# A change to a kernel

A Trainium2 kernel in raw Bass. Each change is traced through the code before it is run; then its result is given, and at the end why.

## The inputs

From the reference program:

~~~python
D_MODEL = 1024
BATCH = 1
SEQ = 512
DEPTH = 2
N_META = 16
MLA_HEADS = 8
Q_LORA = 384
KV_LORA = 256
QK_NOPE = 64
QK_ROPE = 32
V_HEAD = 64
ROPE_THETA = 10000.0
Q_BLOCK = 128
HG_HEADS = 4
HG_KDIM = 128
HG_VDIM = 128
HG_CHUNK = 64
D_FF = 2816
EPS = 1e-6
NEG_BIG = -1e30
F_MIN = 1e-20
MLA_WIDTH = MLA_HEADS * V_HEAD
HG_FWIDTH = HG_HEADS * HG_KDIM
HG_WIDTH = HG_HEADS * HG_VDIM
IN_SPLITS = (Q_LORA, KV_LORA, QK_ROPE, HG_FWIDTH, HG_FWIDTH, HG_WIDTH, HG_WIDTH, D_MODEL, D_MODEL)
D_IN = sum(IN_SPLITS)
DEPTH_2 = 1
SSM_WIDTH = D_MODEL // 2
SSM_GROUP = 16
SSM_GROUPS = SSM_WIDTH // SSM_GROUP
SSM_STATE = 64
N_HEADS = 8
HEAD_DIM = 64
ATTN_WIDTH = N_HEADS * HEAD_DIM
KV_DIM = HEAD_DIM
IDX_HEADS = 4
IDX_DIM = 64
INDEX_TOPK = 256
N_BRANCH = 2
D_FF_2 = -(-8 * D_MODEL // (3 * 256)) * 256
RMS_EPS = 1e-6
DT_MIN = 1e-3
DT_MAX = 1e-1
IN_SIZES = (SSM_WIDTH, ATTN_WIDTH, KV_DIM, KV_DIM, IDX_HEADS * IDX_DIM, IDX_DIM, IDX_HEADS, N_BRANCH * D_MODEL)
def setup_inputs(seed=0):
    out = dict(first_inputs(seed))
    for name, value in second_inputs(seed + 1).items():
        if name != "x":
            out[name + "_2"] = value
    return out
def setup_inputs(seed=0):
    import zlib
    import numpy as np
    out = dict(_drawn_inputs(seed))
    spreads = {}
    factors = {'ffn1_norm': 3.308,
     'mix_norm': 3.058,
     'q_norm': 8.0,
     'kv_norm': 8.0,
     'hg_lb_raw': 2.827,
     'hg_norm': 4.759,
     'ffn2_norm': 3.972,
     'norm1_g_2': 4.723,
     'A_re_2': 64.0,
     'A_im_2': 36.392,
     'log_dt_2': 36.976,
     'B_re_2': 51.296,
     'B_im_2': 51.168,
     'C_re_2': 51.352,
     'C_im_2': 51.816,
     'b_glu_2': 44.317,
     'q_norm_g_2': 8.0,
     'k_norm_g_2': 8.0,
     'idx_k_norm_g_2': 7.672,
     'norm2_g_2': 3.569}
    for name, (base, spread) in spreads.items():
        noise = np.random.default_rng([zlib.crc32(name.encode()), seed]).standard_normal(out[name].shape)
        drawn = base * np.exp(spread * noise) if base else spread * noise
        out[name] = __import__('jax').numpy.asarray(drawn.astype(out[name].dtype))
    for name, factor in factors.items():
        out[name] = (out[name] * factor).astype(out[name].dtype)
    return out
~~~

## The kernel

This version passes the check below. Parts that the changes do not touch are left out, as marked.

~~~python
from contextlib import ExitStack
import itertools
import numpy as np
import concourse.bass as bass
from concourse import mybir
F32 = mybir.dt.float32
F32R = mybir.dt.float32r
I32 = mybir.dt.int32
ALU = mybir.AluOpType
ACT = mybir.ActivationFunctionType
AX = mybir.AxisListType.X
P = 128
D = 1024
KD = D // P
# ... lines 15 to 21 left out
KQ, KKV = QLORA // P, KVLORA // P
# ... lines 23 to 25 left out
FT = DFF // P
SEGS = (8, 8, 6)
GRP, STATE, PCH = 32, 64, 16
# ... lines 29 to 39 left out
assert len(DOWNS) == W_PAIRS and sum(DOWNS) == 4 * KD
W_KT = [KD] * (2 * PLAIN) + [x for nd in DOWNS for x in [KD, KD] + [BLOCK] * nd] + [W_TAIL] * KD
W_UNITS = len(W_KT)
# ... lines 43 to 45 left out
U_C = U_F1 + W_UNITS
U_UQ = U_C + KQ + KKV + 1
U_UKV = U_UQ + 6
U_HG = U_UKV + 8
U_GATE = U_HG + 16
U_PROJ = U_GATE + 16
# ... lines 52 to 55 left out
assert LAYER % 4 == 0 and B2 % 4 == 0
# ... lines 57 to 62 left out
FFN_KT = [kt for nf in SEGS for kt in [KD] * (2 * nf) + [nf] * KD]
# ... lines 64 to 66 left out
assert len(KT1[0]) == LAYER
LEVELS = 5 + 4 * 8
SPL, PAIRS = 4, 2
# ... lines 70 to 100 left out
def build(nc, a, out):
    with ExitStack() as ctx:
# ... lines 103 to 110 left out
        xh = at("xh", [P, KD, T1], F32R)
        xl = at("xl", [P, KD, T1], F32R)
# ... lines 113 to 115 left out
        wl = at("wl", [P, SPL, KD * P], F32R, wo_)
        wh = at("wh", [P, SPL, KD * P], F32R)
# ... lines 118 to 148 left out
        R = at("R", [P, 13120])
# ... lines 150 to 153 left out
        mh = at("mh", [P, KD, T1], F32R, orr)
        ml = at("ml", [P, KD, T1], F32R, orr + KD * T1 * 4)
# ... lines 156 to 163 left out
        aux = ctx.enter_context(nc.psum_tensor("aux", [P, 4, 512], F32))
        aux45, aux67 = aux[:, 0:2, :], aux[:, 2:4, :]
        sb = [pair[i][:, 1, :] for i in range(2)]
        bank = [aux45[:, 0, :], aux45[:, 1, :], aux67[:, 0, :], aux67[:, 1, :]]
# ... lines 168 to 170 left out
        S = {n: ctx.enter_context(nc.semaphore(n)) for n in ("apart warm s5v_in gate_sig gates_in split_hi split_done gemm_done evacuated norm_act x_ready ss_done rms_done rstd_ok "
                  "w_prod w_own w_p1 w_read w_gate w_up w_free w_sum w_hi w_lo w_x w_t w_thi w_tlo silu_done a_done ahi_done a_ready sig_done m_done mhi_done m_ready ones_in consts_in params_in sq_in sq_sum "
                  "dve_step act_step cur_ok rot_done rope_ready rope_copied vt_done vt_copied "
# ... lines 174 to 193 left out
        def tm(i, n=T1):
            return tmp[:, i * T1:i * T1 + n]
        GS, US, A32, SG, SQ, SQA = range(6)
        SQ2 = (SQ, GS)
        ROPED = (SQ, SQA, A32)
        HSQ, HRMS = (SQ, SQA, SG, US), GS
# ... lines 200 to 207 left out
        rstd_q = R[:, 11008:11008 + T1]
# ... lines 209 to 271 left out
        class Plan:
            def __init__(self, steps, slices, units):
                self.slices, self.units = slices, units
                self.tiles = [(k, kt, kk) for k, kt in units for kk in range(kt)]
                self.parts, self.done, at = [], [], 0
                for n in range(steps):
                    self.parts.append([])
                    self.done.append([])
                    for x in slices(n):
                        self.parts[-1].append(self.tiles[at:at + x])
                        self.done[-1].append([units.index((k, kt)) for k, kt, kk in self.tiles[at:at + x] if kk == kt - 1])
                        at += x
                assert at == len(self.tiles), (at, len(self.tiles))
            def ends(self, n, slot):
                return self.done[n][slot]
        class PlanHG(Plan):
            def __init__(self, steps, pattern, whole, silu, sig, f):
                self.silu, self.sig, self.f = silu, sig, f
# ... lines 290 to 297 stand in the diff
        KI, VW, K2, U0, Q0 = 2, 3, 4, 5, 9
        EARLY = 2
        LATE = EARLY + 7
        MORE2 = [(U_GATE2 + g, KD) for g in range(LATE, 16)] + [(U_GLU + j, 4) for j in range(4)] + [(U_PROJ2 + m, 4) for m in range(KD - 2)]
        GELU_AT, GLU_AT, HT_AT = 9, 13, 20
        def slices2(n):
            if n == 0:
                return 8, 3
            if n < 8:
                return 2, 2
            if n < 10:
                return 2, 1
            if n == 10:
                return 6, 3
# ... lines 312 to 321 left out
        class Attn:
            def __init__(self, tt, name, sets, first=0):
                self.tt, self.first, self.groups = tt, first, len(tt) - first
# ... lines 325 to 328 left out
                for s in ("s_done max_done p_done pt_done pt_copied pv_done rinv_ok out_ok" + (" mt_done mt_copied pm_done" if self.meta else "")).split():
                    self.sem[s] = ctx.enter_context(nc.semaphore(f"{name}_{s}"))
                self.chunks = []
                for step in range(self.n):
                    i = first + step // HEADS
                    self.chunks.append([c for c in range(i + 1) if tt[c][1] == 128 or i == 0])
            def at(self, n):
                return self.first + n // HEADS, n % HEADS
# ... lines 337 to 349 left out
        def rounds_until(A, n):
            return n + 1 + sum(1 for i in range(A.groups) if HEADS * i + HEADS < n)
# ... lines 352 to 357 left out
        def _(sp):
            def load(l, k, src, kt, i=0):
                sp.wait_ge(S["gemm_done"], U(l, k, i) + 1)
                apart(sp)
                sp.dma_start(raw[:, k % SPL, 0:kt * P].rearrange("p (k m) -> p k m", k=kt), src).then_inc(raw_loaded[k % SPL], 16)
            def cols(w, l, k0, kt, c0):
                if l is None:
                    v = w[k0 * P:(k0 + kt) * P, :].rearrange("(k p) m -> p k m", p=P)
                    return v[:, :, bass.ds(c0, P)]
                v = w[:, k0 * P:(k0 + kt) * P, :].rearrange("l (k p) m -> l p k m", p=P)
# ... lines 368 to 405 left out
            def tiles(l, ub, w, n, kt, c0=0):
                with sp.Fori(0, n // 4) as i:
                    for j in range(4):
                        load(l, ub + j, cols(w, l, 0, kt, c0 + j * P + i * (4 * P)), kt, i)
            for l in range(DEPTH):
                ffn_w(l, U_F1, a["ffn1_w_gu"], a["ffn1_w_gu"], a["ffn1_w_down"], DFF, l == 0)
                for j in range(KQ + KKV):
                    load(l, U_C + j, cols(a["w_in"], l, 0, KD, j * P), KD)
                load(l, U_C + 5, cols(a["w_kpe"], l, 0, KD, 0), KD)
                for j in range(6):
                    load(l, U_UQ + j, cols(a["w_uq"], l, 0, KQ, j * P), KQ)
# ... lines 417 to 422 left out
                tiles(l, U_GATE, a["w_in"], 2 * KD, KD, h0 + 2048)
# ... lines 424 to 436 left out
        def _(pool):
            pool.sem_inc(S["gemm_done"], SPL)
            pool.sem_inc(S["evacuated"], PAIRS)
            pool.sem_inc(S["w_prod"], 5)
            pool.sem_inc(S["w_free"], 1)
            def split(l, k, kt, i=0, kp=None):
                kp = kt if kp is None else kp
                pool.wait_ge(S["split_hi"], U(l, k, i) + 1)
                for k0 in range(0, kt, kp):
                    n = slice(k0 * P, (k0 + kp) * P)
                    ins = nc.gpsimd.tensor_tensor(wl[:, k % SPL, n], raw[:, k % SPL, n], wh[:, k % SPL, n].bitcast(F32), ALU.subtract)
# ... lines 448 to 452 left out
            def split_half(l, k, i):
                s = k % SPL
                pool.wait_ge(S["split_hi"], U(l, k, i) + 1)
                nc.gpsimd.tensor_tensor(wl[:, s, HK4:2 * HK4], raw[:, s, HK4:2 * HK4], wh[:, s, HK4:2 * HK4].bitcast(F32),
# ... lines 457 to 473 left out
            def ffn(l, ub, beside):
                k = ub
                for g, nf in enumerate(SEGS):
                    if g == len(SEGS) - 1:
                        for j in range(2 * nf):
                            split(l, k + j, KD)
                            next(beside, None)
# ... lines 481 to 484 left out
            for l in range(DEPTH):
                ffn_w(l, U_F1, 2 * l)
                for j in range(6):
                    split(l, U_C + j, KD)
                for j in range(6):
                    split(l, U_UQ + j, KQ)
                run(l, U_UKV, [KKV] * 4, 2)
                run(l, U_HG, [KD] * 4, 4)
                run(l, U_GATE, [KD] * 4, 4, 2)
# ... lines 494 to 498 left out
            def tables(b):
                if b == 0:
                    pool.wait_ge(S["coef_ok"], 1)
                for tab, na, nb, xr, xi, kn in ((WW[b % 2], 0, 1, Dr, Di, CH), (EE[b % 2], 2, 3, Cr, Ci, CH + 1)):
                    if b >= 2:
                        pool.wait_ge(S["mk_done" if kn == CH else "y_done"], b - 1)
                    for g0, n in ((0, 8),) if kn == CH else ((0, 4), (4, 4)):
                        sh = [P, n, kn, PCH]
                        gs = slice(8 * b + g0, 8 * b + g0 + n)
                        part, t = tab[:, g0:g0 + n], bt[:, 0:n * kn * PCH].rearrange("p (g k c) -> p g k c", g=n, k=kn)
# ... lines 509 to 511 left out
                        pstep(nc.gpsimd.tensor_tensor(part, PT[:, na, gs, 0:kn].unsqueeze(3).broadcast_to(sh),
                                                      xr[:, gs, :].unsqueeze(2).broadcast_to(sh), ALU.mult))
                        yield
                        add = nc.gpsimd.tensor_tensor(part, part, t, ALU.add)
# ... lines 516 to 525 left out
            for _ in tab[0]:
                pass
            def more(b, n):
                for _ in range(n):
                    next(tab[b], None)
# ... lines 531 to 535 left out
                split(None, U_GATE2 + g, KD, kp=2)
                if g < 3:
                    more(2, 1)
            more(2, 3)
            split(None, U_GATE2 + EARLY + 3, KD, kp=2)
            more(2, 4)
            split(None, U_GATE2 + EARLY + 4, KD, kp=2)
            more(3, 9)
            assert tabs[0] == 8
            for g in range(EARLY + 5, 16):
                split(None, U_GATE2 + g, KD, kp=2)
            run(None, U_GLU, [4] * 4, 1, 2)
            run(None, U_PROJ2, [4] * 4, 4, 2)
            run(None, U_WO2, [KD] * 4, 2, 2)
# ... lines 550 to 566 stand in the diff
                    if 2 * th == SEQ:
                        return nc.tensor.matmul(pp[:, 0, :], wk, x[:, kk, t0:t0 + SEQ], start=first, stop=last)
                    for h in range(2):
                        mm = nc.tensor.matmul(pp[:, h, 0:th], wk, x[:, kk, t0 + h * th:t0 + (h + 1) * th], start=first, stop=last)
                    return mm
                if whole and ready is None:
                    for n in range(3):
                        if n == 1 and inside is not None:
                            inside()
                        for kk in part:
                            mm = term(kk, n)
                else:
                    for kk in part:
                        if whole and kk == kt - 1:
                            for x in range(kk):
                                term(x, 2)
                        if ready is not None:
                            pe.wait_ge(*ready(kk))
# ... lines 585 to 593 stand in the diff
                if t == KD:
                    pe.wait_ge(S["sq_sum"], KD)
                else:
                    pe.wait_ge(S["x_ready"], t)
                for h in range(2):
                    mm = nc.tensor.matmul(pa[:, h, 0:T // 2], ones, tm(sq)[:, h * (T // 2):(h + 1) * (T // 2)],
                                          start=True, stop=True)
                mm.then_inc(S["ss_done"], 1)
            def norm_sum_2(pa, sq, last):
                for n, x in enumerate((sq, last)):
                    pe.wait_ge(*((S["sq_ok"], KD - 1), (S["sq_act"], KD))[n])
                    for h in range(2):
                        mm = nc.tensor.matmul(pa[:, h, 0:th], ones, tm(x)[:, h * th:(h + 1) * th], start=(n == 0), stop=(n == 1))
                mm.then_inc(S["ss_done"], 1)
            def turn(l, k, n, i, fs, th, xs, a0, nd=2, own=None):
# ... lines 609 to 612 left out
                def tokens(k0, half):
                    return [lambda kk, x=x: x[:, k0 + kk, rows[half]] for x in (xh, xl)]
# ... lines 615 to 623 left out
                up, gate = (wh[:, s, :], wl[:, s, :]), (wh[:, s1, :], wl[:, s1, :])
# ... lines 625 to 641 left out
                if nd:
                    gemm(l, k + 2, BLOCK, xs, th, i, ready=lambda kk: (S["a_ready"], a0))
# ... lines 644 to 653 left out
                if nd > 1:
                    gemm(l, k + 3, BLOCK, xs, th, i)
            def ffn_w(l, ub, fi, x0, T, nrm, fs):
                th = T // 2
                first = nrm == KD
                for j in range(2 * PLAIN):
                    gemm(l, ub + j, KD, (xh, xl), th,
                         ready=(lambda kk: (S["x_ready"], x0 + kk + 1)) if j == 0 else None,
                         sums=((norm_sum, (nrm, T)),) if j == 0 and not first else None,
                         inside=(lambda: norm_sum(nrm, T)) if j == 1 and first else None)
# ... lines 664 to 673 left out
                for part in (range(W_TAIL - 1), (W_TAIL - 1,)):
                    for j in range(2):
                        for kk in part:
                            if j == 0:
                                pe.wait_ge(S["a_ready"], fi * FT + 4 * BLOCK + kk + 1)
                            gemm(l, k + j, W_TAIL, (ah, al), th, part=(kk,))
                for j in range(2, KD):
                    gemm(l, k + j, W_TAIL, (ah, al), th)
            def ffn(l, ub, fi, x0, T, nrm):
                th = T // 2
                k, f0 = ub, 0
                for g, nf in enumerate(SEGS):
                    peel = 0
                    if g == 0:
                        peel = 1
                        for j in range(4 * peel):
                            gemm(l, k + j, KD, (xh, xl), th,
                                 ready=(lambda kk: (S["x_ready"], x0 + kk + 1)) if j == 0 else None,
                                 sums=((norm_sum, (nrm, T)),) if j == 0 else None)
                    with pe.Fori(0, nf // 2 - peel) as i:
                        for j in range(4):
                            gemm(l, k + 4 * peel + j, KD, (xh, xl), th, i)
                    k += 2 * nf
                    with pe.Fori(0, KD // 4) as i:
                        for j in range(4):
                            gemm(l, k + j, nf, (ah, al), th, i,
                                 ready=(lambda kk, f0=f0: (S["a_ready"], fi * FT + f0 + kk + 1)) if j == 0 else None)
                    k += KD
                    f0 += nf
            def proj(l, ub, y, th, yr, t0=0):
                with pe.Fori(0, KD // 4) as i:
# ... lines 705 to 716 stand in the diff
                tt, sm = A.tt, A.sem
                ctr = {"r": 0}
                def scores(n):
                    i, h = A.at(n)
                    st, sz = tt[i]
                    K = st + sz
                    wide = K > 512
                    held = len(A.sets)
                    if n >= held:
                        pe.wait_ge(sm["p_done"], n - held + 1)
                        if A.last(n - 2):
                            pe.wait_ge(sm["mt_copied"], A.at(n - 2)[0])
                    to = A.score(n)
# ... lines 730 to 780 left out
                def turn_out(i):
                    st, sz = tt[i]
                    pe.wait_ge(sm["rinv_ok"], i - A.first + 1)
# ... lines 784 to 824 left out
            for l in range(DEPTH):
# ... lines 826 to 830 left out
                for j in range(KQ + KKV):
                    gemm(l, U_C + j, KD, (xh, xl), th, ready=(lambda kk: (S["x_ready"], xb + kk + 1)) if j == 0 else None,
                         sums=((norm_sum, (xb + KD, T1)),) if j == 0 else None)
                    if j == KQ:
                        norm_sum(xb + KD + KQ, T1)
                gemm(l, U_C + 5, KD, (xh, xl), th)
                norm_sum(xb + KD + KQ + KKV, T1, aux67)
                for j in range(4):
                    gemm(l, U_UQ + j, KQ, (ah, al), th, ready=(lambda kk: (S["x_ready"], xb + KD + kk + 1)) if j == 0 else None)
                def rotate(u, pa=aux45, src=SG):
                    pe.wait_ge(S["evacuated"], U(l, u) + 1 + PAIRS)
                    for h in range(2):
                        mm = nc.tensor.matmul(pa[:, h, 0:th], rotm, tm(src)[:, h * th:(h + 1) * th], start=True, stop=True)
                    mm.then_inc(S["rot_done"], 1)
                rotate(U_C + 5)
                gemm(l, U_UQ + 4, KQ, (ah, al), th)
                gemm(l, U_UQ + 5, KQ, (ah, al), th)
                for j in range(8):
                    if j == 1:
                        rotate(U_UQ + 4, aux45, GS)
                    if j == 2:
                        rotate(U_UQ + 5, aux67, SG)
                    gemm(l, U_UKV + j, KKV, (ah[:, KQ:KQ + KKV, :], al[:, KQ:KQ + KKV, :]), th,
                         ready=(lambda kk: (S["x_ready"], xb + KD + KQ + kk + 1)) if j == 0 else None)
                def v_tiles(*tiles):
                    v_turns(lambda j, st, sz: vT[j][:, st:st + sz], l * 10, tiles)
                def hg_slice(n, slot):
                    if n == slot == 1:
                        pe.wait_ge(S["vt_copied"], l * 10 + 5)
                        nc.tensor.matmul(bank[3], tmeta[0:16, 0:128], vtok[0:16, 0, :],
                                         start=True, stop=True).then_inc(S["vm_done"], 1)
                    for k, kt, kk in PLANS[l].parts[n][slot]:
                        if n == slot == 0:
                            if kk < 2:
                                continue
                            if kk in (4, 6):
                                v_tiles(kk // 2)
                        gemm(l, k, kt, (xh, xl), th, part=(kk,), alone=True)
# ... lines 869 to 873 left out
                t0, T = real(l)
                def first_gate(x):
                    if x == 0:
                        pe.wait_ge(S["evacuated"], U(l, U_GATE) + PAIRS)
                        gemm(l, U_GATE, KD, (xh, xl), T // 2, t0=t0)
                pe.wait_ge(S["evacuated"], U(l, U_HG) + PAIRS)
                for kk in range(2):
                    gemm(l, U_HG, KD, (xh, xl), th, part=(kk,), alone=True)
# ... lines 882 to 887 left out
                lv = 0
                for i, (st, sz) in enumerate(TT1):
                    nl = sz.bit_length()
                    for m in range(nl):
                        if m or i == 0:
                            pe.wait_ge(S["kd_ready"], l * LEVELS + lv + 1)
                        if lv >= 2:
                            pe.wait_ge(S["merged_lv"], l * LEVELS + lv - 1)
                        for h in range(HG):
                            if m == 0:
                                lt, rt, n = HK[:, h, st:st + sz], HQ[:, h, st:st + sz], sz
                            else:
                                lt, rt, n = kd[m % 2][:, h, 0:sz], qd[m % 2][:, h, 0:sz // 2], sz // 2
                            if m and sz == P:
                                for r in (0, 64):
                                    mm = nc.tensor.matmul(bank[lv % 2][r:r + 64, h * 128:h * 128 + n], lt[:, r:r + 64], rt, start=True, stop=True)
# ... lines 904 to 911 stand in the diff
                        lv += 1
                    more_tiles = i < len(TT1) - 1
                    if i == 0:
                        pe.wait_ge(S["vt_copied"], l * 10 + 10)
                    pe.wait_ge(S["kq_ready"], l * 5 + i + 1)
                    if i >= 1:
                        pe.wait_ge(S["s_ready"], l * 4 + i)
                        pe.wait_ge(S["o_evac"], l * 5 + i)
                    if more_tiles:
                        for h in range(HG):
                            mm = nc.tensor.transpose(bank[3][0:sz, h * 128:(h + 1) * 128], kh[:, h, 0:sz], ident)
                        mm.then_inc(S["kht_done"], 1)
                    pe.wait_ge(S["merged_lv"], l * LEVELS + lv)
# ... lines 925 to 952 left out
                for x in range(2, KD):
                    gemm(l, U_PROJ + x, 4, (oh, ol), T // 2, t0=t0)
# ... lines 955 to 960 left out
                proj(l, U_PROJ + KD, (ah[:, 4:8, :], al[:, 4:8, :]), T // 2, l * 8 + 4, t0)
# ... lines 962 to 1004 left out
            for j in range(13 + EARLY):
                gemm(None, U_IN2 + j, KD, (xh, xl), th,
                     ready=(lambda kk: (S["x_ready"], x2 - KD + kk + 1)) if j == 0 else None,
                     sums=((norm_sum_2, (aux45, SQA, SQ2[1])), (norm_sum_2, (aux67, A32, US))) if j == 0 else None)
# ... lines 1009 to 1030 left out
            def gate2(g, part=None):
                if part is None:
                    return gemm(None, U_GATE2 + g, KD, (xh, xl), th)
                for kk in part:
                    gemm(None, U_GATE2 + g, KD, (xh, xl), th, part=(kk,))
# ... lines 1036 to 1068 left out
            def more2(n, slot):
                for k, kt, kk in PLAN2.parts[n][slot]:
                    if k < U_GLU:
                        xs = (xh, xl)
                    elif k < U_PROJ2:
                        xs = (ah, al)
                        pe.wait_ge(S["gl_ready"], kk + 1)
                    else:
                        xs = (ah[:, 4:8, :], al[:, 4:8, :])
                        pe.wait_ge(S["yo_ready"], DEPTH * 8 + kk + 1)
                    gemm(None, k, kt, xs, th, part=(kk,))
            pe.wait_ge(S["y_sb"], 4)
            attention(at2, lambda h, st, sz: q2[64 * (h % 2):64 * (h % 2) + 64, h // 2, st:st + sz],
                      lambda h, c0, c1: kk2[64 * (h % 2):64 * (h % 2) + 64, c0:c1],
                      lambda x, kn, h: vtk[0:kn, x, 0:64], mask2, lambda n: more2(n, 0), lambda n: more2(n, 1),
                      lambda x: gemm(None, U_PROJ2 + KD - 2 + x, 4, (ah[:, 4:8, :], al[:, 4:8, :]), th))
# ... lines 1085 to 1088 left out
        def _(act):
# ... lines 1090 to 1095 left out
            def hi(l, k, i, n, n0=0):
                act.wait_ge(raw_loaded[k % SPL], landed(l, k, i))
                nc.scalar.activation(wh[:, k % SPL, n0:n], raw[:, k % SPL, n0:n], ACT.Copy).then_inc(S["split_hi"], 1)
            def ahead(l, k, i=0, turns=1):
                kts = KT2 if l is None else KT1[l] + W_KT[:AHEAD]
                if k + AHEAD < len(kts):
                    first = 0 if turns > 1 else 4 * i if isinstance(i, int) else 0
                    n = {kts[k + AHEAD + first + 4 * t] for t in range(turns)}
                    assert len(n) == 1
                    hi(l, k + AHEAD, i, P * n.pop())
# ... lines 1106 to 1112 left out
            def units(l, k, n):
                with act.Fori(0, n // 4) as i:
                    for j in range(4):
                        ahead(l, k + j, i, n // 4)
# ... lines 1117 to 1132 left out
            def turn(l, k, n, i, T, f, tile, nd=2, after=2, own=None):
# ... lines 1134 to 1150 left out
                nc.scalar.activation(tm(SG, T), tm(GS, T), ACT.Silu).then_inc(S["silu_done"], 1)
# ... lines 1152 to 1154 left out
            def ffn_w(l, ub, fi, T, nrm, gain, last, fs, own):
# ... lines 1156 to 1158 left out
                for j in range(PLAIN):
                    act.wait_ge(S["evacuated"], U(l, ub + 2 * j) + 1 + PAIRS)
                    nc.scalar.activation(tm(SG, T), tm(GS, T), ACT.Silu).then_inc(S["silu_done"], 1)
# ... lines 1162 to 1181 left out
            def ffn(l, ub, fi, T, nrm, gain, last, hook):
                k, f0 = ub, 0
                for g, nf in enumerate(SEGS):
                    def turn(i, turns, k=k, f0=f0):
                        for j in range(2):
                            act.wait_ge(S["evacuated"], U(l, k + 2 * j, i) + 1 + PAIRS)
                            nc.scalar.activation(tm(SG, T), tm(GS, T), ACT.Silu).then_inc(S["silu_done"], 1)
                            ahead(l, k + 2 * j, i, turns)
                            activated(fi * FT + f0 + j + i * 2, j + i * 2, T)
                            ahead(l, k + 2 * j + 1, i, turns)
# ... lines 1192 to 1199 left out
                    else:
                        for m in range(KD):
                            ahead(l, k + m)
# ... lines 1203 to 1205 left out
            def residual(l, ub, nrm, gain, T):
                for m in range(KD):
                    act.wait_ge(S["evacuated"], U(l, ub + m) + 1 + PAIRS)
                    prep(hT[:, m, T1 - T:T1], gain(m), xh[:, m, 0:T], T)
                    ahead(l, ub + m)
                rms(nrm, T, D, rstd)
            def residual_twice(l, ub, nrm, gain, T):
                for m in range(KD):
                    act.wait_ge(S["evacuated"], U(l, ub + m) + 1 + PAIRS)
                    hm = hT[:, m, T1 - T:T1]
                    nc.scalar.activation(xh[:, m, 0:T], hm, ACT.Copy, scale=gain(m)).then_inc(S["norm_act"], 1)
# ... lines 1217 to 1220 left out
                    ahead(l, ub + m)
# ... lines 1222 to 1224 left out
            def store(l, ub, nrm, gain, T):
                for m in range(KD):
                    ahead(l, ub + m)
                    act.wait_ge(S["evacuated"], U(l, ub + m) + 1 + PAIRS)
                    act.dma_start(out[m * P:(m + 1) * P, :], hT[:, m, N_META:T1]).then_inc(S["stored"], 16)
            def gate(l, ub, g, T, sets):
# ... lines 1231 to 1238 left out
                ahead(l, ub + g)
# ... lines 1240 to 1244 left out
            def merged(l, ub, T, m0):
                for m in range(KD):
                    act.wait_ge(S["m_done"], m0 + m + 1)
                    nc.scalar.activation(mh[:, m, 0:T], tm(MB[m % 2], T), ACT.Copy).then_inc(S["mhi_done"], 1)
                    ahead(l, ub + m)
            def attention(A, between=None, scale=None):
# ... lines 1251 to 1258 left out
                for n in range(A.n):
# ... lines 1260 to 1265 left out
                    if A.meta and i > 0:
                        if h == 0 and i - A.first >= 2:
# ... lines 1268 to 1285 left out
            for m in range(KD):
                act.wait_ge(h_in[m], 16)
                nc.scalar.activation(xh[:, m, :], hT[:, m, :], ACT.Copy, scale=vec[:, V_GAIN + m:V_GAIN + m + 1]).then_inc(S["norm_act"], 1)
# ... lines 1289 to 1297 left out
            rms(0, T1, D, rstd)
            act.dma_start(con[:, 0:C_ONES], a["shape_consts"][:, 0:C_ONES]).then_inc(S["consts_in"], 16)
            act.dma_start(con[:, C_MASK:NCONST], a["shape_consts"][:, C_MASK:NCONST]).then_inc(S["consts_in"], 16)
            act.dma_start(s5v[:, :], a["s5_vectors"]).then_inc(S["s5v_in"], 16)
            for l in range(DEPTH):
                nb = 1 + l * NORMS
                act.wait_ge(S["cur_ok"], l + 2)
                ffn_w(l, U_F1, l * 2, T1, nb, lambda m: gcur[:, KD + m:KD + m + 1], residual, 2 * l, lambda m: gcur[:, m:m + 1])
                if l == 0:
                    act.wait_ge(S["consts_in"], 32)
                for j in range(KQ + KKV):
                    act.wait_ge(S["evacuated"], U(l, U_C + j) + 1 + PAIRS)
                    prep(ckr[:, j, :], pcur[:, j:j + 1], ah[:, j, :], T1)
                    ahead(l, U_C + j)
# ... lines 1312 to 1318 stand in the diff
                                             ACT.Copy).then_inc(S["rope_copied"], 1)
                    for n in (j - 10,) if j in (11, 12) else ():
                        act.wait_ge(S["rope_ready"], 3 * l + n + 1)
# ... lines 1322 to 1327 stand in the diff
                        for q in PLANS[l].ends(n, slot):
                            ahead(l, U_HG + q)
                    if n == PLANS[l].silu:
                        act.wait_ge(S["evacuated"], U(l, U_HG + 8) + PAIRS)
                        for x in (HQ, HGT):
                            for j in range(4):
                                nc.scalar.activation(x[:, j, :], x[:, j, :], ACT.Silu).then_inc(S["hg_act"], 1)
                    if n == PLANS[l].sig:
                        act.wait_ge(S["evacuated"], U(l, U_HG + 12) + PAIRS)
                        for j in range(4):
                            nc.scalar.activation(HK[:, j, :], HF[:, j, :], ACT.Sigmoid, scale=-1.0)
                            nc.scalar.activation(HF[:, j, :], HF[:, j, :], ACT.Sigmoid).then_inc(S["hg_act"], 1)
                attention(at1[l], hg_inputs)
                for i, (st, sz) in enumerate(TT1):
                    act.wait_ge(S["vt_done"], l * 10 + 5 + i + 1)
                    nc.scalar.activation(vtok2[0:sz, i, :], bank[3 - i % 2][0:sz, :], ACT.Copy).then_inc(S["vt_copied"], 1)
                t0, T = real(l)
                lv = g = 0
                for i, (st, sz) in enumerate(TT1):
                    lv += sz.bit_length()
                    while g < 2 * KD - 1 and OUT_AT[g] < lv:
                        gate(l, U_GATE, g, T, l)
                        g += 1
                    if i == len(TT1) - 1:
                        assert g == 2 * KD - 1
                        gates = gates2 if T == SEQ else gates1
                        gates_back(l, U_GATE, T, gates, l, 0)
                        gate(l, U_GATE, g, T, l)
                        gates_back(l, U_GATE, T, gates, l, KD)
                    if i < len(TT1) - 1:
# ... lines 1358 to 1361 left out
                        nc.scalar.activation(oh[:, i, t0:T1], oT[:, i, t0:T1], ACT.Copy).then_inc(S["oth"], 1)
# ... lines 1363 to 1366 left out
                ahead(l, U_PROJ)
# ... lines 1368 to 1372 left out
                ahead(l, U_PROJ + 1)
                ahead(l, U_PROJ + 2)
                for h in range(HG):
                    act.wait_ge(S["yb_in"], l * HG + h + 1)
                    nc.scalar.activation(ah[:, 4 + h, :], tm((A32, SQ)[h % 2]), ACT.Copy).then_inc(S["ybhi"], 1)
                    for x in ((), (3, 4), (5,), (6, 7))[h]:
                        ahead(l, U_PROJ + x)
# ... lines 1380 to 1412 left out
            def rms2(j):
# ... lines 1414 to 1416 left out
                nc.scalar.activation(tm(GS, SEQ), bank[2], ACT.Sqrt, scale=1.0 / 64, bias=eps[:, 0:1]).then_inc(S["n2_rms"], 1)
# ... lines 1418 to 1452 left out
            for j in range(13):
# ... lines 1454 to 1461 left out
                ahead(None, U_IN2 + j)
# ... lines 1463 to 1502 left out
            def s5_out(n):
# ... lines 1504 to 1510 left out
                for slot in range(2 if n else 0):
# ... lines 1512 to 1514 left out
                    for q in PLAN2.ends(n - 2, slot) if n >= 2 else ():
                        if MORE2[q][0] >= U_PROJ2:
                            ahead(None, MORE2[q][0])
# ... lines 1518 to 1529 left out
                if 0 <= j < 4:
                    act.wait_ge(S["evacuated"], U(None, U_GLU + j) + 1 + PAIRS)
                    nc.scalar.activation(glu[j], glu[j], ACT.Tanh, scale=0.5, bias=hbg[:, j:j + 1]).then_inc(S["gl_sig"], 1)
                    ahead(None, U_GLU + j)
# ... lines 1534 to 1539 left out
            assert [MORE2[q][0] - U_PROJ2 for n in range(30) for x in range(2) for q in PLAN2.ends(n, x)][-1] == 4
            ahead(None, U_PROJ2 + 5)
            act.wait_ge(at2.sem["out_ok"], at2.groups)
            nc.scalar.activation(ah[:, 0:4, 384:SEQ], oT[:, :, 384:SEQ], ACT.Copy).then_inc(S["oth"], 2)
            ahead(None, U_PROJ2 + 6)
            ahead(None, U_PROJ2 + 7)
# ... lines 1546 to 1550 left out
        def _(dve):
            step = Seq(dve, S["dve_step"])
            v = nc.vector
            def evac(l, k, dst, scale, th, i=0, alone=False, units=1):
                dve.wait_ge(S["gemm_done"], U(l, k, i) + 1 + SPL)
                v.tensor_tensor(halves(dst, th), psum_pair(0 if alone else k, th), halves(scale, th), ALU.mult).then_inc(S["evacuated"], units)
            def evac_tanh(k, dst, gate):
                dve.wait_ge(S["gemm_done"], U(None, k) + 1 + SPL)
                v.scalar_tensor_tensor(dst, gate, 1.0, psum_pair(k, SEQ // 2).rearrange("p a t -> p (a t)"), ALU.add, ALU.mult).then_inc(S["evacuated"], 1)
            def prep(t, src, gain, hi, lo, T, first, sq=SQ):
                dve.wait_ge(S["norm_act"], t + 1)
                if first:
# ... lines 1563 to 1575 left out
            def residual(l, ub, factor, t0, nrm, gain, T):
                for m in range(KD):
                    add_residual(l, ub + m, m, factor, T)
                    prep(t0 + m, hT[:, m, T1 - T:T1], gain(m), xh[:, m, 0:T], xl[:, m, 0:T], T, m == 0)
                inv_rms(nrm, T, rstd)
            def residual_twice(l, ub, factor, t0, gain, T):
                def tile(m):
                    dve.wait_ge(S["norm_act"], t0 + m + 1)
                    v.scalar_tensor_tensor(xl[:, m, 0:T], hT[:, m, T1 - T:T1], gain(m), xh[:, m, 0:T].bitcast(F32), ALU.mult, ALU.subtract).then_inc(S["x_ready"], 1)
# ... lines 1585 to 1638 left out
            def turn(l, k, n, i, T, factor, f, tile, ms, following):
                th = T // 2
                last = 1 if following is None else 3
                p1, u2, u3, u4 = tm(SQA)[:, 0:th], tm(GS)[:, th:T], tm(SQ)[:, th:T], tm(SQ)[:, 0:th]
# ... lines 1643 to 1658 left out
                v.tensor_tensor(halves(tm(GS, T), th), aux[:, 0:2, 0:th], twice(u3), ALU.add).then_inc(S["w_up"], 1)
                dve.wait_ge(S["w_up"], n * 2 + 1)
                v.tensor_tensor(tm(GS, T), tm(GS, T), rstd[:, 0:T], ALU.mult).then_inc(S["w_gate"], 1)
# ... lines 1662 to 1674 left out
            def ffn_w(l, ub, fi, T, factor, last, fs, own):
                th, n0 = T // 2, W_PAIRS * fs
                apart(dve)
                for j in range(PLAIN):
                    evac(l, ub + 2 * j, tm(GS, T), rstd[:, 0:T], th)
# ... lines 1680 to 1685 left out
                    evac(l, ub + 2 * j + 1, tm(US, T), rstd[:, 0:T], th, units=3 if j == PLAIN - 1 else 1)
# ... lines 1687 to 1705 left out
            def ffn(l, ub, fi, T, factor, last, hook):
                k, f0, th = ub, 0, T // 2
                apart(dve)
                for g, nf in enumerate(SEGS):
                    with dve.Fori(0, nf // 2) as i:
                        for j in range(2):
                            kj, tile = k + 2 * j, j + i * 2
                            evac(l, kj, tm(GS, T), rstd[:, 0:T], th, i)
                            evac(l, kj + 1, tm(US, T), rstd[:, 0:T], th, i)
# ... lines 1715 to 1726 left out
            def gate(l, ub, g, T, sets, scale):
                if g >= 2:
                    dve.wait_ge(gate_stored[g % 2], sets * (KD * 16) + g // 2 * 16)
                evac(l, ub + g, gst[:, g % 2, 0:T], scale, T // 2)
            def gated(l, k, m, gates, T):
                if l is None:
                    return evac_tanh(k, gates[:, m, :], gates[:, m, :])
                evac(l, k, gates[:, m, :], gates[:, m, :], T // 2)
            def merged(l, ub, gates, T, m0):
                def lo(m):
                    dve.wait_ge(S["mhi_done"], m0 + m + 1)
                    v.tensor_tensor(ml[:, m, 0:T], tm(MB[m % 2], T), mh[:, m, 0:T].bitcast(F32), ALU.subtract).then_inc(S["m_ready"], 1)
                for m in range(KD):
# ... lines 1740 to 1744 left out
                    else:
                        evac(l, ub + m, buf, gates[:, KD + m, :], T // 2)
# ... lines 1747 to 1751 left out
            def attention(A, out_to, between=None, before=None, scale=None, tail=None):
# ... lines 1753 to 1788 left out
                def inverse(i):
                    st, sz = tt[i]
                    dve.wait_ge(sm["p_done"], (i - A.first + 1) * HEADS)
# ... lines 1792 to 1794 left out
                def scale_out(i):
# ... lines 1796 to 1801 left out
                    dve.wait_ge(sm["pv_done"], (i - A.first + 1) * (HEADS // 2))
# ... lines 1803 to 1805 left out
                    dve.wait_ge(sm["out_ok"], i - A.first + 1)
# ... lines 1807 to 1844 left out
            for m in range(KD):
                dve.wait_ge(S["norm_act"], m + 1)
                v.scalar_tensor_tensor(xl[:, m, :], hT[:, m, :], vec[:, V_GAIN + m:V_GAIN + m + 1], xh[:, m, :].bitcast(F32),
# ... lines 1848 to 1857 left out
            for l in range(DEPTH):
# ... lines 1859 to 1869 left out
                for j in range(KQ + KKV):
                    evac(l, U_C + j, ckr[:, j, :], rstd[:, :], th)
# ... lines 1872 to 1874 left out
                inv_rms(nb + 1, T1, rstd_q)
                def rope(n, pa=aux45, src=SG):
                    dve.wait_ge(S["rot_done"], 3 * l + n + 1)
                    v.tensor_tensor(tm(US), tm(src), con[:, C_COS:C_COS + T1], ALU.mult)
                    yield
                    step(v.tensor_tensor(halves(tm(A32), th), pa[:, :, 0:th], halves(con[:, C_SIN:C_SIN + T1], th), ALU.mult))
                    yield
                    v.tensor_tensor(tm(ROPED[n]), tm(US), tm(A32), ALU.add).then_inc(S["rope_ready"], 1)
                    dve.wait_ge(S["rope_ready"], 3 * l + n + 1)
                    apart(dve)
                    yield
                evac(l, U_C + 5, tm(SG), rstd[:, :], th)
                for j in range(4):
                    dve.wait_ge(S["gemm_done"], U(l, U_UQ + j) + 1 + SPL)
                    v.tensor_tensor(halves(qT[0:64, 2 * j, :], th), psum_pair(U_UQ + j, th)[0:64], halves(rstd_q[0:64, :], th), ALU.mult)
                    v.tensor_tensor(halves(qT[0:64, 2 * j + 1, :], th), psum_pair(U_UQ + j, th)[64:128], halves(rstd_q[64:128, :], th),
                                    ALU.mult).then_inc(S["evacuated"], 1)
                    if j == 1:
# ... lines 1893 to 1901 stand in the diff
                for j in range(4):
                    k = U_UKV + 2 * j
                    dve.wait_ge(S["gemm_done"], U(l, k) + 1 + SPL)
                    v.tensor_tensor(halves(kT[0:64, 2 * j, :], th), psum_pair(k, th)[0:64], halves(rstd_kv[0:64, :], th), ALU.mult)
                    v.tensor_tensor(halves(kT[0:64, 2 * j + 1, :], th), psum_pair(k, th)[64:128], halves(rstd_kv[64:128, :], th),
                                    ALU.mult).then_inc(S["evacuated"], 1)
                    next(turned, None)
                    evac(l, k + 1, vT[j], rstd_kv, th)
                    next(turned, None)
                dve.wait_ge(S["rope_copied"], 3 * l + 3)
                apart(dve)
                def v_copies(*tiles):
                    for i in tiles:
                        st, sz = TT1[i]
# ... lines 1916 to 1920 left out
                def hg_evac(n, slot):
                    if n == slot == 0:
                        v_copies(2, 3, 4)
                    for q in PLANS[l].ends(n, slot):
                        evac(l, U_HG + q, hg_dst[q], rstd[:, :], th, alone=True)
# ... lines 1926 to 1940 left out
                t0, T = real(l)
                gates = gates2 if T == SEQ else gates1
                def due(lv):
                    if lv in OUT_AT:
                        gate(l, U_GATE, OUT_AT.index(lv), T, l, rstd[:, t0:T1])
                lv = 0
                for i, (st, sz) in enumerate(TT1):
# ... lines 1948 to 1950 left out
                    def merge(m, n, sz=sz):
                        dve.wait_ge(S["lv_done"], l * LEVELS + n + 1)
                        if n >= 1:
                            dve.wait_ge(S["merged_lv"], l * LEVELS + n)
# ... lines 1955 to 1969 left out
                    dve.wait_ge(S["kd_ready"], l * LEVELS + lv + 1)
# ... lines 1971 to 1973 left out
                    due(lv)
                    lv += 1
                    for m in range(1, nl):
# ... lines 1977 to 1979 left out
                        if m >= 3:
                            dve.wait_ge(S["lv_done"], l * LEVELS + lv - 1)
# ... lines 1982 to 1984 left out
                        dve.wait_ge(S["kd_ready"], l * LEVELS + lv + 1)
                        due(lv)
# ... lines 1987 to 1991 left out
                        merge(m - 1, lv - 1)
                        lv += 1
# ... lines 1994 to 1996 left out
                    merge(nl - 1, lv - 1)
# ... lines 1998 to 2000 left out
                    v.tensor_tensor(ol[:, i, t0:T1], oT[:, i, t0:T1], oh[:, i, t0:T1].bitcast(F32), ALU.subtract).then_inc(S["yo_ready"], 1)
# ... lines 2002 to 2040 left out
            def reduce_angle(x, t):
                step(v.tensor_scalar(t, x, 1.0 / (2 * np.pi), MAGIC, ALU.mult, ALU.add))
                step(v.tensor_scalar(t, t, MAGIC, None, ALU.subtract))
                for part in (TWO_PI_HI, TWO_PI_MID, TWO_PI_LO):
                    step(v.scalar_tensor_tensor(x, t, -part, x, ALU.mult, ALU.add))
# ... lines 2046 to 2107 left out
            def s5_tables(g, m):
                if (g, m) in ((0, 3), (0, 4), (0, 6), (0, 7), (1, 1), (1, 5), (1, 6), (1, 7)):
                    next(pieces)
                if (g, m) == (1, 7):
                    next(pieces, None)
# ... lines 2113 to 2115 left out
            assert next(pieces, None) is None
# ... lines 2117 to 2126 left out
            def norm2(j):
                t, g = ((ki2, V_IG), (kk2, V_KG))[j]
                dve.wait_ge(S["n2_rms"], j + 1)
                v.reciprocal(tm(US, SEQ), tm(GS, SEQ)).then_inc(S["n2_inv"], 1)
# ... lines 2131 to 2156 left out
            def pick(n):
                for _ in range(n):
                    next(selection, None)
# ... lines 2160 to 2174 left out
            for j in range(13):
                evac(None, U_IN2 + j, dsts[j], rstd2[:, :], th)
# ... lines 2177 to 2231 left out
                        v.tensor_copy(halves(glu[k - U_GLU], th), psum_pair(k, th)).then_inc(S["evacuated"], 1)
# ... lines 2233 to 2278 left out
def shape_constants():
# ... lines 2280 to 2292 left out
    for lv in range(8):
        half = 1 << lv >> 1
        same = s == t if lv == 0 else (s >> lv == t >> lv) & (s & half == 0) & (t & half != 0)
        c[:, C_MASK + lv * P:C_MASK + (lv + 1) * P] = same
# ... lines 2297 to 2351 left out
~~~

## The check

Each version is built for the chip and then run in the instruction-level simulator with its race detector on. The run must end, and the outputs must be finite and agree with the reference within bounds. A version can fail by a data race, a semaphore race, a deadlock, NaN or inf, wrong values, a read of memory that it has not written, or a refusal by the build. The simulator fills memory that was never written with NaN and refuses most reads of bytes that still belong to an earlier tile.

## Change 1, to the kernel above

~~~diff
--- before.py
+++ after.py
@@ -290,8 +290,12 @@
                 super().__init__(steps, lambda n: (KD, sum(pattern(n))) if n in whole else pattern(n), [(U_HG + q, KD) for q in range(16)])
         PLANS = (PlanHG(40, lambda n: ((0, 3), (0, 3), (0, 2))[n % 3] if n < 39 else (0, 0), (0, 24, 33), 23, 32, 34),
                  PlanHG(32, lambda n: (0, 4) if n < 26 else (0, 0), (0, 16, 24), 15, 23, 25))
-        GATE_AT = (0, 1, 5, 7, 9, 11, 13, 15, 17, 19, 21, 23, 25, 29, 31, 33)
-        OUT_AT = (3,) + GATE_AT[2:] + (35,)
+        GATE_TILES = (2, 2, 2, 3, 3) + (3, 4, 3, 4, 3, 4, 4, 4) * 3 + (5, 4, 4, 4, 4, 0, 0, 0)
+        assert len(GATE_TILES) == LEVELS and sum(GATE_TILES) == KD * (2 * KD - 1)
+        gate_tiles = [(g, kk) for g in range(1, 2 * KD) for kk in range(KD)]
+        GATE_PARTS = [gate_tiles[sum(GATE_TILES[:lv]):sum(GATE_TILES[:lv + 1])] for lv in range(LEVELS)]
+        OUT_AT = [2] + [lv + 2 for g in range(1, 2 * KD) for lv in range(LEVELS) if (g, KD - 1) in GATE_PARTS[lv]]
+        assert len(set(OUT_AT)) == 2 * KD
         def real(l):
             return (N_META, SEQ) if l == DEPTH - 1 else (0, T1)
         IN2 = (10, 11, 12, 9, 8, 0, 1, 2, 3, 4, 5, 6, 7)
@@ -550,17 +554,16 @@
             ffn_w(None, U_F3, 3)
         @block.tensor
         def _(pe):
-            def gemm(l, k, kt, xs, th, i=0, ready=None, t0=0, sums=None, part=None, alone=False, inside=None):
+            def gemm(l, k, kt, xs, th, i=0, ready=None, t0=0, sums=None, part=None, alone=False, inside=None, terms=(0, 1, 2)):
                 whole = part is None
                 part = range(kt) if whole else part
-                if part[0] == 0:
+                if part[0] == 0 and 0 in terms:
                     pe.wait_ge(S["split_hi"], U(l, k, i) + 1)
                     pe.wait_ge(S["evacuated"], U(l, k, i) + (PAIRS if alone else 1))
                 s = k % SPL
                 pp = pair[0 if alone else k % PAIRS]
-                terms = ((wh, xs[0]), (wh, xs[1]), (wl, xs[0]))
                 def term(kk, n):
-                    w, x = terms[n]
+                    w, x = ((wh, xs[0]), (wh, xs[1]), (wl, xs[0]))[n]
                     if n == 2 and kk == 0:
                         pe.wait_ge(S["split_done"], U(l, k, i) + 1)
                     wk, first, last = w[:, s, kk * P:(kk + 1) * P], kk == 0 and n == 0, kk == kt - 1 and n == 2
@@ -585,9 +588,9 @@
                         if sums is not None and kk == kt - 1:
                             for f, at in sums:
                                 f(*at)
-                        for n in range(2 if whole and kk < kt - 1 else 3):
+                        for n in range(2) if whole and kk < kt - 1 else terms:
                             mm = term(kk, n)
-                if part[-1] == kt - 1:
+                if part[-1] == kt - 1 and 2 in terms:
                     mm.then_inc(S["gemm_done"], 1)
             def norm_sum(t, T, pa=aux45, sq=SQA):
                 pe.wait_ge(S["ones_in"], 16)
@@ -705,12 +708,12 @@
                     for j in range(4):
                         gemm(l, ub + j, 4, y, th, i, ready=(lambda kk: (S["yo_ready"], yr + kk + 1)) if j == 0 else None, t0=t0)
             def wo(l, ub, th, m0):
-                for part in (range(KD - 1), (KD - 1,)):
+                for part, terms in ((range(KD - 1), (0, 1)), (range(KD - 1), (2,)), ((KD - 1,), (0, 1, 2))):
                     for j in range(2):
                         for kk in part:
-                            if j == 0:
+                            if j == 0 and 0 in terms:
                                 pe.wait_ge(S["m_ready"], m0 + kk + 1)
-                            gemm(l, ub + j, KD, (mh, ml), th, part=(kk,))
+                            gemm(l, ub + j, KD, (mh, ml), th, part=(kk,), terms=terms)
                 for j in range(2, KD):
                     gemm(l, ub + j, KD, (mh, ml), th)
             def attention(A, lhs_q, rhs_k, v_of, mask_of, between=None, after=None, tail=None):
@@ -904,8 +907,8 @@
                             else:
                                 mm = nc.tensor.matmul(bank[lv % 2][0:sz, h * 128:h * 128 + n], lt, rt, start=True, stop=True)
                         mm.then_inc(S["lv_done"], 1)
-                        if lv in GATE_AT[1:]:
-                            gemm(l, U_GATE + GATE_AT.index(lv), KD, (xh, xl), T // 2, t0=t0)
+                        for g, kk in GATE_PARTS[lv]:
+                            gemm(l, U_GATE + g, KD, (xh, xl), T // 2, t0=t0, part=(kk,))
                         if lv >= LEVELS - 2:
                             pe.wait_ge(S["yo_ready"], l * 8 + 4)
                             gemm(l, U_PROJ + lv - (LEVELS - 2), 4, (oh, ol), T // 2, t0=t0)
@@ -1312,7 +1315,8 @@
                 rms(nb + 1, T1, QLORA, rstd_q, aux45, 1, QK ** -0.5)
                 rms(nb + 2, T1, KVLORA, rstd_kv, aux67)
                 for j in range(1 + 6 + 8):
-                    ahead(l, U_C + 5 + j)
+                    if j != 11:
+                        ahead(l, U_C + 5 + j)
                     if j == 6:
                         act.wait_ge(S["rope_ready"], 3 * l + 1)
                         nc.scalar.activation(kT[64:96, :, :], tm(ROPED[0])[64:96, :].unsqueeze(1).broadcast_to([ROPE, HEADS, T1]),
@@ -1322,6 +1326,8 @@
                         for x in range(4):
                             ins = nc.scalar.activation(qT[64:96, 4 * (n - 1) + x, :], tm(ROPED[n])[32 * x:32 * x + 32, :], ACT.Copy)
                         ins.then_inc(S["rope_copied"], 1)
+                    if j == 11:
+                        ahead(l, U_C + 5 + j)
                 nc.scalar.activation(rsum[:, 1, 7:8], eps[:, 0:1], ACT.Exp)
                 def hg_inputs(n):
                     for slot in range(2):
@@ -1893,9 +1899,11 @@
                         dve.wait_ge(S["rms_done"], nb + 3)
                         v.reciprocal(rstd_kv[:, 0:th], rstd_kv[:, 0:th])
                 v.reciprocal(rstd_kv[:, th:T1], rstd_kv[:, th:T1]).then_inc(S["rstd_ok"], 1)
-                for _ in rope(0):
+                first = rope(0)
+                next(first)
+                evac(l, U_UQ + 4, tm(GS), rstd_q, th)
+                for _ in first:
                     pass
-                evac(l, U_UQ + 4, tm(GS), rstd_q, th)
                 evac(l, U_UQ + 5, tm(SG), rstd_q, th)
                 turned = itertools.chain(rope(1, aux45, GS), rope(2, aux67, SG))
                 dve.wait_ge(S["rstd_ok"], nb + 3)
~~~

### Trace

1. The diff in order.
 - Plan: `GATE_AT` becomes `GATE_TILES`, `GATE_PARTS` and a computed `OUT_AT`.
 - `gemm`: new argument `terms`, which gates the first waits, the products and the `gemm_done` increment.
 - `wo`: three passes over units `ub`, `ub+1` (both PSUM pairs), waits on `m_ready`.
 - PE level loop: gate matmuls issued by single K tiles, in `pair`.
 - ACT: `ahead` for j == 11 moves behind the rope copy (`split_hi`, `rope_copied`).
 - DVE: the evacuation of `U_UQ + 4` into `tm(GS)` moves into the middle of `rope(0)` (`US`, `A32`, `SG`, `aux45`, `evacuated`, `rope_ready`).

2. Asserts of the plan. The length is 5 + 24 + 8 = 37, and `LEVELS = 5 + 4 * 8` = 37. The sum is 12 + 3·29 + 21 = 120 = 8·15. Running totals: level 3 is 9, level 4 is 12, level 12 is 41, level 20 is 70, level 28 is 99, level 29 is 104, level 33 is 120. Gates 1 to 15 end at levels 3, 6, 8, 10, 12, 14, 17, 19, 21, 23, 26, 28, 29, 31, 33. So `OUT_AT` = 2, 5, 8, 10, 12, 14, 16, 19, 21, 23, 25, 28, 30, 31, 33, 35: sixteen distinct values. Both asserts hold, and ACT's `assert g == 2 * KD - 1` also holds, since all fifteen earlier values lie below 37.

3. Can the PE block on a gate that the DVE cannot yet evacuate? `pe.wait_ge(S["evacuated"], U(l, k, i) + 1)`, with 2 preset, asks for unit k−2. First tiles of gates 2 to 15 fall at levels 3, 6, 8, 10, 12, 15, 17, 19, 21, 24, 26, 28, 30, 32. The gates needed leave at 2, 5, 8, 10, 12, 14, 16, 19, 21, 23, 25, 28, 30, 31. The DVE's printed path to `due(L)` needs `lv_done` only up to level L−2. The PE issues level S before it blocks, and no needed L exceeds S. Token tiles end at levels 4, 12, 20, 28 and 36; in each pair L lies in the PE's token tile or an earlier one, for example 28 with 28 and 21 with 21. The printed waits form no cycle. The lines inside the levels that are left out are not judged.

4. Do the split gate groups keep their accumulation? `first` is `kk == 0 and n == 0` and `last` is `kk == kt - 1 and n == 2`. The level matmuls in between go to `bank[lv % 2]`, which is aux, while the gates write `pair`. The Trainium skill's PSUM page confines what a first matmul clears to its own bank and quadrants, so no partial sum is lost. `gemm_done` comes once, at kk = 7, and the `split_done` wait at kk = 0 covers the unit.

5. `terms` and `wo`. The default (0, 1, 2) reproduces the old loops: whole units take `range(2)` before the last kk and three products on it. In `wo`, pass one on kk 0..6 takes products 0 and 1 and performs the first waits. Pass two takes product 2, with `split_done` awaited at kk = 0. Pass three takes kk = 7 with all products, the stop flag and `gemm_done`. Units `ub` and `ub + 1` lie in different pairs. `m_ready` is awaited for j = 0 before every first read of a kk, and the PE queue keeps that order for j = 1. Sums are complete and the waits are no earlier in a harmful way; this hunk closes.

6. ACT at j = 11. The copy waits for `rope_ready` 3l+2. The DVE issues that on the third `next(turned)`, after evacuating units `U_UKV` to `U_UKV + 2`. Those units' hi halves come from `ahead` calls with j ≤ 10, for any AHEAD of at least 1. `ahead` calls still run in unit order, so the `split_hi` count keeps its meaning. No hang arises.

7. DVE rope. `next(first)` runs only to the first yield: wait on `rot_done` 3l+1, then `tm(US) = tm(SG) * cos`. Next comes `evac(l, U_UQ + 4, tm(GS), rstd_q, th)`, with its `evacuated` increment. Only then does `first` resume with `step(v.tensor_tensor(halves(tm(A32), th), pa[:, :, 0:th], ...))`, where `pa` is the default `aux45`. SBUF first: `GS` is not touched by `rope(0)`, and `SG` is overwritten by the `U_UQ + 5` evacuation only after the generator ends. The SBUF side shows no conflict.

8. Who writes `aux45` next, and on what permission? At j == 1 the PE calls `rotate(U_UQ + 4, aux45, GS)`. Its only wait is `pe.wait_ge(S["evacuated"], U(l, u) + 1 + PAIRS)`, which is met by the evacuation of `U_UQ + 4`. In the earlier order that evacuation stood after the whole of `rope(0)`, including its `rope_ready` wait, so the permission implied that the sine product had finished reading `aux45`. Now the increment precedes that read.

9. Does something else on the PE path restore the order? After `rotate(U_C + 5)` the PE issues `U_UQ + 4`, `U_UQ + 5` and `U_UKV`.
 - `U_UKV` waits for `evacuated` at U+1, which asks for unit `U_UQ + 4` again.
 - It waits for `x_ready` of the KV tiles, which `norm_sum(xb + KD + KQ + KKV, T1, aux67)` had to await earlier.
 - It waits for `split_hi`: `U_UKV` is `U_C + 12`, and ACT's `ahead` at j = 6 or earlier covers it, before ACT's `rope_ready` wait at j == 6.
 - `split_done` follows from `split_hi` through the Pool.
 - The evacuation of `U_UQ + 5`, which does follow the read, is first needed by `U_UKV + 1`, issued after this `rotate`.
 So nothing orders the DVE read of `aux45` before the PE write of the same two banks.

10. How likely is it in time? The `U_UKV` matmuls usually give the DVE time to finish, so the values may come out right. Ordering by duration is not ordering, though. The Trainium skill's PSUM page asks that accesses of two engines to one bank and quadrant be semaphore-guarded, and names an unguarded overlap a collision.

11. Weighing. The gate schedule, `terms`, `wo` and the moved `ahead` close on printed lines. The DVE hunk releases the PE to overwrite `aux45` before the second op of `rope(0)` has read it. That lack of order exists in every schedule and comes up in layer 0, before the gate levels. The forecast is a data race between the DVE's read and the PE's rotation matmul on `aux45`.

Verdict before the run: it fails with a data race (chance of passing: 6 in 100).

### Result

The version failed with a data race.

~~~text
PsumBankConflict: PSUM bank conflict (core 0): PE WRITE(aux) and the earlier DVE READ(aux) both use PSUM bank 4, partitions 0-31, and nothing orders them: the earlier instruction is DVE instruction #415 and engine PE is only synchronized with DVE instructions through #414.
Prior Instruction I-26293 : DVE TensorTensor out=[dt.float32@tmp_63_set+1056:[[3168, 128], [1, 528]]] in=[dt.float32@aux_set:[[2048, 128], [512, 2], [1, 264]], dt.float32@con_65_set+2324:[[2939, 128], [1, 528]]] op=AluOpType.mult  update:S[dve_step]++1
Current Instruction I-6422 :  PE Matmult wait:S[evacuated]>=97 out=[dt.float32@aux_set:[[2048, 128], [1, 264]]] in=[dt.float32@tmp_63_set:[[3168, 128], [1, 264]], dt.float32@con_65_set+256:[[2939, 128], [1, 128]]] start_tensor_calc=True stop_tensor_calc=True tile_size=(128, 128) tile_position=(0, 0) 
~~~

## Trying a fix

Steps 8 and 9 found this fault. DVE #415 is the sine product of `rope(0)` on `aux45`; #414 is the moved evacuation, whose `evacuated` count (97) releases the PE's `rotate(U_UQ + 4, aux45, GS)`. The evacuation must follow that product; it can still precede the final add.

~~~diff
--- before.py
+++ after.py
@@ -1902,4 +1902,5 @@
                 first = rope(0)
                 next(first)
+                next(first)
                 evac(l, U_UQ + 4, tm(GS), rstd_q, th)
                 for _ in first:
~~~

The second `next(first)` issues the read of `aux45` before the increment that releases `rotate`, so the PE's wait covers it. The evacuation writes only `GS`, which the remaining add does not use, and no count or wait changes. The product needs only `rot_done`, already awaited, so no deadlock is added. The remaining risk is a fault in the later gate levels or `wo` that this early race hid. Chance of passing: 84 in 100.

The patched version passed the check.

The run confirms that the second `next(first)` cures the race; nothing was run on a chip. No part of the change was tested alone. The evacuation of `U_UQ + 4` no longer runs before the sine product, but still before the add. "The evacuation must follow that product" is too strong: a PE wait for `rope_ready` at `3 * l + 1` before that `rotate` would also do, and would keep the evacuation's place.

## Why change 1 failed

The rule that decides the case is the one the Trainium skill's PSUM page gives: two engines' accesses to one bank and quadrant are guarded by semaphores, even a read against a write. Before the change, `rope(0)` ran to its end, with its `rope_ready` wait, ahead of this evacuation, so `evacuated` vouched for the read too. Whether the two overlap on a chip was not run.

The trace in hindsight. Steps 7 to 9 decided it, and they hold; the passing run of the patched version agrees.

Step 4 holds, as do the sums in step 2. Step 5's "whole units take `range(2)`" is true only of whole units that are given `ready`; the others take the unchanged `for n in range(3)` loop, so its conclusion stands. Step 3 is false in "needs `lv_done` only up to level L−2": at the first level of a later token tile, `merge(nl - 1, lv - 1)` of the previous tile comes before `due(lv)`, so L = 5 and L = 21 need level L−1. The conclusion stands, since PE has issued level S, at least L, by then.

Step 10's "usually give the DVE time" was a guess. Step 3 set aside left-out level lines, and step 6 assumed the unprinted AHEAD to be at least 1.

To carry over. When an instruction that increments a semaphore moves ahead of other work on the same engine, list every wait of another engine that its increment meets, and check that no read or write now left behind it was covered only by that increment.
